# Reworked hand-off of the modulation-row staging buffer between the scalar and vector engines in the projection stage

A Trainium2 kernel in raw Bass, reviewed for correctness before it was run.

## The reference

~~~python
import math
import jax, jax.numpy as jnp
from jax import lax
import numpy as np
D_MODEL = 2048
BATCH = 1
SEQ = 256
DEPTH = 1
GRID_W = 64
CTX_LEN = 256
EPS = 1e-6
N_MOD = 6
HY_WIDTH = D_MODEL // 2
FILT_EMB = 33
FILT_BANDS = (FILT_EMB - 1) // 2
FILT_ORDER = 64
FILT_TARGET = 1e-2
FILT_DECAY_FAST = 0.3
FILT_DECAY_SLOW = 1.5
FILT_MIN_DECAY = math.log(FILT_TARGET) / FILT_DECAY_SLOW
FILT_MAX_DECAY = math.log(FILT_TARGET) / FILT_DECAY_FAST
FILT_SHIFT = 0.05
DA_HEADS = 8
DA_HEAD_DIM = 64
DA_V_DIM = 2 * DA_HEAD_DIM
DA_WIDTH = DA_HEADS * DA_V_DIM
ROPE_BASE = 10000.0
ROPE_AXIS_DIM = DA_HEAD_DIM // 2
Q_BLOCK = 128
PEER_HEADS = 8
PEER_N_KEYS = 128
PEER_N_EXPERTS = PEER_N_KEYS * PEER_N_KEYS
PEER_TOPK = 16
PEER_DK = 256
PEER_DK_HALF = PEER_DK // 2
PEER_BLOCK = 128
DA_Q_OFF = 3 * HY_WIDTH
DA_K_OFF = DA_Q_OFF + DA_HEADS * 2 * DA_HEAD_DIM
DA_V_OFF = DA_K_OFF + DA_HEADS * 2 * DA_HEAD_DIM
GATE_OFF = DA_V_OFF + DA_WIDTH
IN_COLS = GATE_OFF + 2 * D_MODEL
kernel_name = "hyena_diffattn_peer_hybrid_block"
def rmsnorm(x, g):
    xf = x.astype(jnp.float32)
    y = xf * lax.rsqrt(jnp.mean(xf * xf, axis=-1, keepdims=True) + EPS)
    return (y * g.astype(jnp.float32)).astype(x.dtype)
def modulate(h, shift, scale):
    return h * (1 + scale) + shift
def short_conv(u, w, b):
    up = jnp.pad(u, ((0, 0), (1, 1), (0, 0)))
    return up[:, :-2] * w[0] + up[:, 1:-1] * w[1] + up[:, 2:] * w[2] + b
def hyena_filter_spectrum(L, f_w1, f_b1, f_w2, f_b2, f_w3, f_b3, f_wout, f_freq):
    f32 = jnp.float32
    t = jnp.linspace(0.0, 1.0, L, dtype=f32)[:, None]
    w = 2.0 * math.pi * jnp.arange(L, dtype=f32)[:, None] / L
    bands = jnp.linspace(1e-4, FILT_BANDS - 1, FILT_BANDS, dtype=f32)[None, :]
    z = jnp.concatenate([t, jnp.cos(bands * w), -jnp.sin(bands * w)], axis=-1).astype(f_w1.dtype)
    h = jnp.sin(f_freq * (z @ f_w1 + f_b1))
    h = jnp.sin(f_freq * (h @ f_w2 + f_b2))
    h = jnp.sin(f_freq * (h @ f_w3 + f_b3))
    h = (h @ f_wout).astype(f32)
    deltas = jnp.abs(jnp.linspace(FILT_MIN_DECAY, FILT_MAX_DECAY, HY_WIDTH, dtype=f32))
    window = jnp.exp(-t * deltas[None, :]) + FILT_SHIFT
    h_fwd = h[:, :HY_WIDTH] * window
    h_bwd = h[:, HY_WIDTH:] * window
    k = jnp.concatenate([h_fwd, jnp.zeros((1, HY_WIDTH), f32), h_bwd[1:][::-1]], axis=0)
    return jnp.fft.rfft(k, axis=0)
def fft_long_conv(u, k_spec, bias):
    L = u.shape[1]
    uf = jnp.fft.rfft(u.astype(jnp.float32), n=2 * L, axis=1)
    y = jnp.fft.irfft(uf * k_spec[None], n=2 * L, axis=1)[:, :L]
    return (y + u.astype(jnp.float32) * bias.astype(jnp.float32)).astype(u.dtype)
def hyena_mix(p_hy, conv_w, conv_b, f_w1, f_b1, f_w2, f_b2, f_w3, f_b3, f_wout, f_freq, bias):
    L = p_hy.shape[1]
    z = short_conv(p_hy, conv_w, conv_b)
    v, x1, x0 = jnp.split(z, 3, axis=-1)
    k_spec = hyena_filter_spectrum(L, f_w1, f_b1, f_w2, f_b2, f_w3, f_b3, f_wout, f_freq)
    return x0 * fft_long_conv(v * x1, k_spec, bias)
def split_qkv(p):
    B, L, _ = p.shape
    q = p[..., DA_Q_OFF:DA_K_OFF].reshape(B, L, DA_HEADS, 2, DA_HEAD_DIM)
    k = p[..., DA_K_OFF:DA_V_OFF].reshape(B, L, DA_HEADS, 2, DA_HEAD_DIM)
    v = p[..., DA_V_OFF:GATE_OFF].reshape(B, L, DA_HEADS, DA_V_DIM)
    return q, k, v
def rope_axis(xa, pos):
    half = ROPE_AXIS_DIM // 2
    inv = ROPE_BASE ** (-jnp.arange(0, half, dtype=jnp.float32) / half)
    ang = pos.astype(jnp.float32)[:, None] * inv[None, :]
    cos = jnp.cos(ang)[None, :, None, None, :].astype(xa.dtype)
    sin = jnp.sin(ang)[None, :, None, None, :].astype(xa.dtype)
    x1, x2 = xa[..., :half], xa[..., half:]
    return jnp.concatenate([x1 * cos - x2 * sin, x2 * cos + x1 * sin], axis=-1)
def rope2d(x, row_pos, col_pos):
    return jnp.concatenate([rope_axis(x[..., :ROPE_AXIS_DIM], row_pos),
                            rope_axis(x[..., ROPE_AXIS_DIM:], col_pos)], axis=-1)
def diff_attend(q, k, v, lam):
    s = jnp.einsum('bqhcd,bkhcd->bhcqk', q, k).astype(jnp.float32) * (DA_HEAD_DIM ** -0.5)
    p = jax.nn.softmax(s, axis=-1)
    a = (p[:, :, 0] - lam * p[:, :, 1]).astype(v.dtype)
    return jnp.einsum('bhqk,bkhe->bqhe', a, v)
def diff_head_out(o, subln, lam_init):
    B, L = o.shape[:2]
    return (rmsnorm(o, subln) * (1.0 - lam_init)).reshape(B, L, DA_WIDTH)
def merge_branches(y_hy, y_da, gates, w_hy_out, w_da_out, w_o):
    g_hy, g_da = jnp.split(gates, 2, axis=-1)
    m = jax.nn.sigmoid(g_hy) * (y_hy @ w_hy_out) + jax.nn.sigmoid(g_da) * (y_da @ w_da_out)
    return m @ w_o
def peer(h, w_q, keys, u_tab, v_tab):
    B, L, D = h.shape
    hb = h.reshape(-1, PEER_BLOCK, D)
    def block(hx):
        n = hx.shape[0]
        q = (hx @ w_q).reshape(n, PEER_HEADS, 2, PEER_DK_HALF)
        s = jnp.einsum('nhpd,phkd->nhpk', q, keys)
        sv, si = lax.top_k(s, PEER_TOPK)
        cand_s = (sv[:, :, 0, :, None] + sv[:, :, 1, None, :]).reshape(n, PEER_HEADS, PEER_TOPK * PEER_TOPK)
        cand_i = (si[:, :, 0, :, None] * PEER_N_KEYS + si[:, :, 1, None, :]).reshape(n, PEER_HEADS, PEER_TOPK * PEER_TOPK)
        top_s, top_p = lax.top_k(cand_s, PEER_TOPK)
        idx = jnp.take_along_axis(cand_i, top_p, axis=-1)
        g = jax.nn.softmax(top_s.astype(jnp.float32), axis=-1)
        act = jax.nn.gelu(jnp.einsum('nd,nhkd->nhk', hx, u_tab[idx]), approximate=False)
        wgt = (g * act.astype(jnp.float32)).astype(hx.dtype)
        return jnp.einsum('nhk,nhkd->nd', wgt, v_tab[idx])
    return lax.map(block, hb).reshape(B, L, D)
def setup_inputs(seed: int = 0) -> dict:
    key = jax.random.key(seed)
    ks = jax.random.split(key, 32)
    f32 = jnp.float32
    D, C = D_MODEL, HY_WIDTH
    def nrm(k, shape, scale):
        return jax.random.normal(k, shape, f32) * scale
    return {
        "x": nrm(ks[0], (BATCH, SEQ, D), 1.0),
        "c": nrm(ks[1], (BATCH, D), 1.0),
        "ctx": nrm(ks[2], (BATCH, CTX_LEN, D), 1.0),
        "c_ctx": nrm(ks[3], (D,), 1.0),
        "w_mod": nrm(ks[4], (DEPTH, D, N_MOD * D), 0.5 * D ** -0.5),
        "b_mod": nrm(ks[5], (DEPTH, N_MOD * D), 0.01),
        "norm_pre_mix": 1.0 + nrm(ks[6], (DEPTH, D), 0.05),
        "norm_post_mix": 1.0 + nrm(ks[7], (DEPTH, D), 0.05),
        "norm_pre_ffn": 1.0 + nrm(ks[8], (DEPTH, D), 0.05),
        "norm_post_ffn": 1.0 + nrm(ks[9], (DEPTH, D), 0.05),
        "w_in": nrm(ks[10], (DEPTH, D, IN_COLS), D ** -0.5),
        "hy_conv_w": nrm(ks[11], (DEPTH, 3, 3 * C), 3 ** -0.5),
        "hy_conv_b": nrm(ks[12], (DEPTH, 3 * C), 0.01),
        "filt_w1": nrm(ks[13], (DEPTH, FILT_EMB, FILT_ORDER), FILT_EMB ** -0.5),
        "filt_b1": nrm(ks[14], (DEPTH, FILT_ORDER), 0.1),
        "filt_w2": nrm(ks[15], (DEPTH, FILT_ORDER, FILT_ORDER), FILT_ORDER ** -0.5),
        "filt_b2": nrm(ks[16], (DEPTH, FILT_ORDER), 0.1),
        "filt_w3": nrm(ks[17], (DEPTH, FILT_ORDER, FILT_ORDER), FILT_ORDER ** -0.5),
        "filt_b3": nrm(ks[18], (DEPTH, FILT_ORDER), 0.1),
        "filt_w_out": nrm(ks[19], (DEPTH, FILT_ORDER, 2 * C), 0.1 * FILT_ORDER ** -0.5),
        "filt_freq": 1.0 + nrm(ks[20], (DEPTH, FILT_ORDER), 0.05),
        "hy_bias": nrm(ks[21], (DEPTH, C), 0.1),
        "da_lambda": nrm(ks[22], (DEPTH, 4, DA_HEAD_DIM), 0.1),
        "da_subln": 1.0 + nrm(ks[23], (DEPTH, DA_V_DIM), 0.05),
        "w_hy_out": nrm(ks[24], (DEPTH, C, D), C ** -0.5),
        "w_da_out": nrm(ks[25], (DEPTH, DA_WIDTH, D), DA_WIDTH ** -0.5),
        "w_o": nrm(ks[26], (DEPTH, D, D), D ** -0.5),
        "peer_w_q": nrm(ks[27], (DEPTH, D, PEER_HEADS * PEER_DK), D ** -0.5),
        "peer_keys": nrm(ks[28], (DEPTH, 2, PEER_HEADS, PEER_N_KEYS, PEER_DK_HALF), PEER_DK_HALF ** -0.5),
        "peer_u": nrm(ks[29], (DEPTH, PEER_N_EXPERTS, D), D ** -0.5),
        "peer_v": nrm(ks[30], (DEPTH, PEER_N_EXPERTS, D), D ** -0.5),
    }
def reference(x, c, ctx, c_ctx, w_mod, b_mod, norm_pre_mix, norm_post_mix, norm_pre_ffn, norm_post_ffn,
              w_in, hy_conv_w, hy_conv_b, filt_w1, filt_b1, filt_w2, filt_b2, filt_w3, filt_b3,
              filt_w_out, filt_freq, hy_bias, da_lambda, da_subln, w_hy_out, w_da_out, w_o,
              peer_w_q, peer_keys, peer_u, peer_v):
    B, T, D = x.shape
    rows = T // GRID_W
    row_pos = jnp.repeat(jnp.arange(rows, dtype=jnp.int32), GRID_W)
    col_pos = jnp.tile(jnp.arange(GRID_W, dtype=jnp.int32), rows)
    n_blocks = T // Q_BLOCK
    cx = ctx
    for l in range(DEPTH):
        last = l == DEPTH - 1
        mod_lat = (jax.nn.silu(c) @ w_mod[l] + b_mod[l]).reshape(B, 1, N_MOD, D)
        mod_ctx = (jax.nn.silu(c_ctx) @ w_mod[l] + b_mod[l]).reshape(1, 1, N_MOD, D)
        sh1, sc1, g1, sh2, sc2, g2 = [mod_lat[:, :, i] for i in range(N_MOD)]
        csh1, csc1, cg1, csh2, csc2, cg2 = [mod_ctx[:, :, i] for i in range(N_MOD)]
        hy_args = (hy_conv_w[l], hy_conv_b[l], filt_w1[l], filt_b1[l], filt_w2[l], filt_b2[l],
                   filt_w3[l], filt_b3[l], filt_w_out[l], filt_freq[l], hy_bias[l])
        lam_init = 0.8 - 0.6 * math.exp(-0.3 * l)
        lam_p = da_lambda[l].astype(jnp.float32)
        lam = jnp.exp(jnp.sum(lam_p[0] * lam_p[1])) - jnp.exp(jnp.sum(lam_p[2] * lam_p[3])) + lam_init
        u_lat = modulate(rmsnorm(x, norm_pre_mix[l]), sh1, sc1)
        u_ctx = modulate(rmsnorm(cx, norm_pre_mix[l]), csh1, csc1)
        p_lat = u_lat @ w_in[l]
        p_ctx = u_ctx @ w_in[l]
        y_hy = hyena_mix(p_lat[..., :DA_Q_OFF], *hy_args)
        q_lat, k_lat, v_lat = split_qkv(p_lat)
        q_lat = rope2d(q_lat, row_pos, col_pos)
        k_lat = rope2d(k_lat, row_pos, col_pos)
        q_ctx, k_ctx, v_ctx = split_qkv(p_ctx)
        k_all = jnp.concatenate([k_ctx, k_lat], axis=1)
        v_all = jnp.concatenate([v_ctx, v_lat], axis=1)
        q_blocks = q_lat.reshape(B, n_blocks, Q_BLOCK, DA_HEADS, 2, DA_HEAD_DIM).swapaxes(0, 1)
        o_blocks = lax.map(lambda qb: diff_attend(qb, k_all, v_all, lam), q_blocks)
        o_lat = o_blocks.swapaxes(0, 1).reshape(B, T, DA_HEADS, DA_V_DIM)
        y_da = diff_head_out(o_lat, da_subln[l], lam_init)
        mix_lat = merge_branches(y_hy, y_da, p_lat[..., GATE_OFF:], w_hy_out[l], w_da_out[l], w_o[l])
        x = x + g1 * rmsnorm(mix_lat, norm_post_mix[l])
        if not last:
            y_hy_c = hyena_mix(p_ctx[..., :DA_Q_OFF], *hy_args)
            y_da_c = diff_head_out(diff_attend(q_ctx, k_ctx, v_ctx, lam), da_subln[l], lam_init)
            mix_ctx = merge_branches(y_hy_c, y_da_c, p_ctx[..., GATE_OFF:], w_hy_out[l], w_da_out[l], w_o[l])
            cx = cx + cg1 * rmsnorm(mix_ctx, norm_post_mix[l])
        h_lat = modulate(rmsnorm(x, norm_pre_ffn[l]), sh2, sc2)
        x = x + g2 * rmsnorm(peer(h_lat, peer_w_q[l], peer_keys[l], peer_u[l], peer_v[l]), norm_post_ffn[l])
        if not last:
            h_ctx = modulate(rmsnorm(cx, norm_pre_ffn[l]), csh2, csc2)
            cx = cx + cg2 * rmsnorm(peer(h_ctx, peer_w_q[l], peer_keys[l], peer_u[l], peer_v[l]), norm_post_ffn[l])
    return x
_drawn_inputs = setup_inputs
def setup_inputs(seed=0):
    import zlib
    import numpy as np
    out = dict(_drawn_inputs(seed))
    spreads = {}
    factors = {'norm_post_ffn': 3.797, 'hy_conv_b': 3.23, 'da_lambda': 3.0}
    for name, (base, spread) in spreads.items():
        noise = np.random.default_rng([zlib.crc32(name.encode()), seed]).standard_normal(out[name].shape)
        drawn = base * np.exp(spread * noise) if base else spread * noise
        out[name] = __import__('jax').numpy.asarray(drawn.astype(out[name].dtype))
    for name, factor in factors.items():
        out[name] = (out[name] * factor).astype(out[name].dtype)
    return out
~~~

## The kernel before

This version passed the check below.

Parts that the change does not touch are left out, as marked.

~~~python
from contextlib import ExitStack
import math
import numpy as np
import concourse.bass as bass
from concourse import mybir
F32 = mybir.dt.float32
U32 = mybir.dt.uint32
I32 = mybir.dt.int32
ALU = mybir.AluOpType
ACT = mybir.ActivationFunctionType
AX = mybir.AxisListType
P = 128
ARENA_KB = 204
D = 2048
SEQ = 256
CTX = 256
TT = SEQ // P
KD = D // P
C = D // 2
KC = C // P
GRID_W = 64
EPS = 1e-6
HEADS = 8
HD = 64
KV = CTX + SEQ
Q_OFF = 3 * C
K_OFF = Q_OFF + C
V_OFF = K_OFF + C
GATE_OFF = V_OFF + C
IN_COLS = GATE_OFF + 2 * D
N_MOD = 6
LAM_INIT = 0.8 - 0.6 * math.exp(0.0)
FILT_EMB = 33
FILT_ORDER = 64
PEER_HEADS = 8
N_KEYS = 128
N_EXPERTS = N_KEYS * N_KEYS
TOPK = 16
DK_HALF = 128
HP = 2 * PEER_HEADS
N = 512
KH = 8
RING = 4
SLOTS = 16
LOWEST = -3.0e38
TWO_PI_HI = 6.28125
TWO_PI_LO = 2.0 * math.pi - 6.28125
ROUND = 1.5 * 2.0 ** 23
MODULATE_END = 2 * (2 * D // N)
PROJECT_END = MODULATE_END + 2 * (2 * C // N) + 2 * (4 * C // N)
ATTEND_END = PROJECT_END + 2 * (2 * D // N)
BRANCH_END = ATTEND_END + 2 * (D // N)
OUT_END = BRANCH_END + 2 * (D // N)
ALL_END = OUT_END + 2 * (D // N)
V_C, V_CCTX, V_NORM, V_BSH, V_BSC = 0, 16, 32, 48, 64
def constants():
# ... lines 57 to 69 left out
    window_b[0] = 0.0
    half = HD // 4
    inv = 10000.0 ** (-np.arange(half, dtype=f64) / half)
    row = np.repeat(np.arange(SEQ // GRID_W), GRID_W)[:, None] * inv
    col = np.tile(np.arange(GRID_W), SEQ // GRID_W)[:, None] * inv
# ... lines 75 to 77 left out
    return {
# ... lines 79 to 82 left out
        "k_iota": f(np.tile(np.arange(TOPK), (P, 1))),
# ... lines 84 to 114 left out
class Chain:
    def __init__(self, eng, sem, base=0):
        self.eng, self.sem, self.base, self.n = eng, sem, base, 0
    def link(self, ins, then=None):
# ... lines 119 to 121 left out
        if then is not None:
            self.eng.sem_inc(then, 1)
def rsqrt(nc, ch, x, y, tmp):
    ch.link(nc.vector.tensor_scalar(tmp.bitcast(I32), x.bitcast(I32), 1, None, ALU.logical_shift_right))
# ... lines 126 to 131 left out
def build(nc, io, out):
    with ExitStack() as whole:
        def sem(name):
            return whole.enter_context(nc.semaphore(name))
        def scratch(name, shape):
            return nc.dram_tensor(name, shape, F32).ap()
        mod_rows = scratch("mod_rows", (4, D))
        filt_spec = scratch("filt_spec", (P, 4, C))
        shifted = scratch("shifted", (SEQ + 2, 3 * C))
        psA = whole.enter_context(nc.psum_tensor("psA", [P, 4, N], F32))
        psB = whole.enter_context(nc.psum_tensor("psB", [P, 4, N], F32))
        arena = whole.enter_context(nc.sbuf_tensor("arena", [P, ARENA_KB * 256], F32))
        ident = whole.enter_context(nc.sbuf_tensor("ident", [P, P], F32))
        ones = whole.enter_context(nc.sbuf_tensor("ones", [P, 1], F32))
        cols = whole.enter_context(nc.sbuf_tensor("cols", [P, 80], F32))
        small = whole.enter_context(nc.sbuf_tensor("small", [P, 8 + 4 * HD], F32))
# ... lines 148 to 281 left out
            def _(pe):
                pe.wait_ge(s_con, 16)
                pe.wait_ge(s_silu, 1)
                nc.tensor.transpose(psB[:, 2, 0:80], vecs[0:80, :], ident[0:80, 0:80]).then_inc(s_cols, 1)
                pe.wait_ge(s_flt, 16 * 12)
                nc.tensor.matmul(psB[0:FILT_ORDER, 3, 0:SEQ], fw1[:], zT[:], start=True, stop=True).then_inc(s_fp, 1)
                for layer in range(2):
                    pe.wait_ge(s_fs, layer + 1)
                    nc.tensor.matmul(psB[0:FILT_ORDER, 3, 0:SEQ], fw23[:, layer, :], feat[:, layer % 2, :],
                                     start=True, stop=True).then_inc(s_fp, 1)
                for i in range(4):
                    pe.wait_ge(s_norm, i + 1)
                    for kq in range(4):
                        n = 4 * i + kq
                        if n >= 2:
                            pe.wait_ge(s_xe, n - 1)
                        for k in range(4 * kq, 4 * kq + 4):
                            m = nc.tensor.transpose(psB[:, n % 2, (k % 4) * P:(k % 4) * P + P],
                                                    xin[:, i, k * P:(k + 1) * P], ident[:])
                        m.then_inc(s_xt, 1)
                pe.wait_ge(s_fs, 3)
                pe.wait_ge(s_xe, 16)
                for t in range(TT):
                    if t:
                        pe.wait_ge(s_hf, 4)
                    for j in range(4):
                        m = nc.tensor.matmul(psB[:, j, :], feat[:, 0, t * P:(t + 1) * P], fwout[:, j * N:(j + 1) * N],
                                             start=True, stop=True)
                        m.then_inc(s_wo2, 1)
                pe.wait_ge(s_colsb, 1)
                for j in range(8):
                    for hf in range(2):
                        n = 2 * j + hf
                        gemm_half(pe, n, [lambda k, hf=hf: cols[:, hf * KH + k:hf * KH + k + 17:16]])
                    if j == 1:
                        pe.wait_ge(s_hf, 8)
                        for part in range(4):
                            for nh in range(2):
                                q = 2 * part + nh
                                if q >= 4:
                                    pe.wait_ge(s_spe, q - 3)
                                f0 = (part % 2) * P
                                for t in range(TT):
                                    m = nc.tensor.matmul(psB[:, q % 4, :], dft[:, part // 2, t, f0:f0 + P],
                                                         filt[:, part // 2, t, nh * N:(nh + 1) * N],
                                                         start=(t == 0), stop=(t == TT - 1))
                                m.then_inc(s_sp, 1)
                pe.wait_ge(a_free, 8)
                pe.wait_ge(s_spe, 8)
                for j in range(2 * KD):
                    m = nc.tensor.transpose(psB[:, 0, 2 * j:2 * j + 2], mod_row[:, j * P:(j + 1) * P], ident[0:2, 0:2])
                m.then_inc(s_mt, 1)
            @block.vector
            def _(v):
                ch = Chain(v, s_v1)
                v.wait_ge(s_cols, 1)
                nc.vector.tensor_copy(cols[:, 0:80], psB[:, 2, 0:80]).then_inc(s_colsb, 1)
                def sine_argument(layer):
                    v.wait_ge(s_flt, 16 * 12)
                    v.wait_ge(s_fp, layer + 1)
                    ch.link(nc.vector.tensor_scalar(arg[:, 0, :], psB[0:FILT_ORDER, 3, 0:SEQ], fcol[:, layer:layer + 1],
                                                    fcol[:, 3:4], ALU.add, ALU.mult))
                    ch.link(nc.vector.tensor_scalar(arg[:, 1, :], arg[:, 0, :], 0.5 / math.pi, ROUND, ALU.mult, ALU.add))
                    ch.link(nc.vector.tensor_scalar(arg[:, 1, :], arg[:, 1, :], -ROUND, None, ALU.add))
                    ch.link(nc.vector.scalar_tensor_tensor(arg[:, 0, :], arg[:, 1, :], -TWO_PI_HI, arg[:, 0, :], ALU.mult, ALU.add))
                    ch.link(nc.vector.scalar_tensor_tensor(arg[:, 0, :], arg[:, 1, :], -TWO_PI_LO, arg[:, 0, :], ALU.mult, ALU.add))
                    nc.vector.tensor_scalar(arg[:, 0, :], arg[:, 0, :], 3.1415925, -3.1415925, ALU.min, ALU.max).then_inc(s_fa, 1)
                sine_argument(0)
                for i in range(4):
                    v.wait_ge(s_x[i], 16)
                    ch.link(nc.vector.tensor_tensor_reduce(spec[:, 0:2, :].rearrange("p a c -> p (a c)"), xin[:, i, :],
                                                           xin[:, i, :], 1.0, 0.0, ALU.mult, ALU.add, rstd[:, i:i + 1]))
                    ch.link(nc.vector.tensor_scalar(rstd[:, i:i + 1], rstd[:, i:i + 1], 1.0 / D, EPS, ALU.mult, ALU.add))
                    rsqrt(nc, ch, rstd[:, i:i + 1], rtmp[:, 0:1], rtmp[:, 1:2])
                    nc.vector.tensor_scalar(xin[:, i, :], xin[:, i, :], rtmp[:, 0:1], None, ALU.mult).then_inc(s_norm, 1)
                    if i < 2:
                        sine_argument(i + 1)
                for t in range(TT):
                    v.wait_ge(s_win, 32 * (t + 1))
                    for nh in range(2):
                        cs = slice(nh * N, (nh + 1) * N)
                        v.wait_ge(s_wo2, 4 * t + nh + 3)
                        ch.link(nc.vector.tensor_tensor(window[:, 1, cs], psB[:, 2 + nh, :], window[:, 1, cs], ALU.mult))
                        ch.link(nc.vector.tensor_tensor(window[:, 0, cs], psB[:, nh, :], window[:, 0, cs], ALU.mult))
                        nc.vector.tensor_tensor(filt[:, 0, t, cs], window[:, 0, cs], window[:, 1, cs], ALU.add).then_inc(s_hf, 1)
                        nc.vector.tensor_tensor(filt[:, 1, t, cs], window[:, 1, cs], window[:, 0, cs], ALU.subtract).then_inc(s_hf, 1)
                    if t == 0:
                        v.wait_ge(s_hf, 4)
                        ch.link(nc.vector.tensor_tensor(filt[0:1, 0, 0, :], filt[0:1, 0, 0, :], bias_row[:], ALU.add))
                for j in range(8):
                    v.wait_ge(a_full, j + 1)
                    nc.vector.tensor_copy(mod_row[:, j * N:(j + 1) * N], psA[0:2, j % 4, :]).then_inc(a_free, 1)
                v.wait_ge(s_mt, 1)
                mc = psB[:, 0, 0:4 * KD].rearrange("p (j r) -> p j r", r=2)
                for r in range(2):
                    ch.link(nc.vector.tensor_tensor(shift[:, r, :], mc[:, 0:KD, r], cols[:, V_BSH:V_BSH + KD], ALU.add))
                    ch.link(nc.vector.tensor_tensor(gain[:, r, :], mc[:, KD:2 * KD, r], cols[:, V_BSC:V_BSC + KD], ALU.add))
                    ch.link(nc.vector.scalar_tensor_tensor(gain[:, r, :], gain[:, r, :], 1.0, cols[:, V_NORM:V_NORM + KD],
                                                           ALU.add, ALU.mult))
                v.wait_ge(s_xe, 16)
                for r, dst in ((0, uT), (1, uctxT)):
                    for k in range(KD):
                        nc.vector.tensor_scalar(dst[:, k, :], dst[:, k, :], gain[:, r, k:k + 1], shift[:, r, k:k + 1],
                                                ALU.mult, ALU.add).then_inc(s_mod, 1)
        with ExitStack() as st:
            p_in = at(152, TT, N)
            p_prev = at(156, TT, N)
            p_next = at(160, TT, N)
            taps = at(164, 3, N)
            tap_bias = at(170, N)
            t_tmp = at(172, TT, N)
            z_tmp = at(176, TT, N)
            wm = at(180, 2, 2, C)
            acc = at(196, 2, C)
            rope = at(180, 2, TT, HD)
            H_CHUNKS = 3 * C // N
            KV_CHUNKS = 2 * C // N
            VECS = 4
            s_wm = [sem("s_wm0"), sem("s_wm1")]
            s_wmu, s_acc, s_mrow, s_mcopy = sem("s_wmu"), sem("s_acc"), sem("s_mrow"), sem("s_mcopy")
            s_mout = [sem("s_mout0"), sem("s_mout1")]
            s_zero, s_zout, s_pout, s_shift, s_taps, s_conv = (sem("s_zero"), sem("s_zout"), sem("s_pout"),
                                                               sem("s_shift"), sem("s_taps"), sem("s_conv"))
            s_rope, s_v2, s_v2m = sem("s_rope"), sem("s_v2"), sem("s_v2m")
            block = st.enter_context(nc.Block())
            first_bank = place[MODULATE_END][0]
            kv_bank = first_bank
            hy_bank = kv_bank + KV_CHUNKS * 2 * TT
            q_bank = hy_bank + H_CHUNKS * TT
            @block.sync
            def _(sp):
                n = MODULATE_END + RING
                for i in range(8 * VECS * 2):
                    vec, half, kp = i // 16, (i // 8) % 2, i % 8
                    if i >= 2:
                        sp.wait_ge(s_wmu, i - 1)
                    col = (2 + vec) * D + half * C
                    sp.dma_start(wm[:, i % 2, :, :],
                                 io["w_mod"][0, 2 * kp * P:2 * (kp + 1) * P, col:col + C].rearrange("(k p) n -> p k n", p=P)
                                 ).then_inc(s_wm[i % 2], 16)
                    if i % 8 == 7:
                        stream(sp, n, n + 1)
                        n += 1
                stream(sp, n, PROJECT_END + RING)
            @block.scalar
            def _(act):
                def evacuate(bank, dst):
                    act.wait_ge(a_full, bank + 1)
                    return nc.scalar.activation(dst, psA[:, bank % 4, :], ACT.Copy).then_inc(a_free, 1)
                def mod_row_out(i):
                    act.wait_ge(s_mrow, i + 1)
                    nc.scalar.activation(acc[0:1, i % 2, :], psB[0:1, 2 * (i % 2):2 * (i % 2) + 2, :].rearrange("p a n -> p (a n)"),
                                         ACT.Copy).then_inc(s_mcopy, 1)
                    act.wait_ge(s_mcopy, i + 1)
                    act.dma_start(mod_rows[i // 2:i // 2 + 1, (i % 2) * C:(i % 2 + 1) * C], acc[0:1, i % 2, :]).then_inc(s_mout[i % 2], 16)
                for j in range(KV_CHUNKS):
                    dst = (k_all, v_all)[j // 2]
                    for i in range(2 * TT):
                        evacuate(kv_bank + 2 * TT * j + i, dst[:, i, (j % 2) * N:(j % 2 + 1) * N])
                    if j:
                        mod_row_out(2 * j - 2)
                        mod_row_out(2 * j - 1)
                for j in range(H_CHUNKS):
                    if j:
                        act.wait_ge(s_conv, j)
                        act.wait_ge(s_pout, 16 * j)
                    for t in range(TT):
                        evacuate(hy_bank + TT * j + t, p_in[:, t, :])
                    if j == 0:
                        mod_row_out(2 * KV_CHUNKS - 2)
                        mod_row_out(2 * KV_CHUNKS - 1)
                for j in range(C // N):
                    for t in range(TT):
                        evacuate(q_bank + TT * j + t, q_lat[:, t, j * N:(j + 1) * N])
                for half in range(2):
                    act.wait_ge(s_mout[half], 16 * VECS)
            @block.gpsimd
            def _(pool):
                nc.gpsimd.memset(z_tmp[0:3, :, :], 0.0).then_inc(s_zero, 1)
                pool.wait_ge(s_zero, 1)
                zeros = z_tmp[0:3, :, :].rearrange("p t n -> p (t n)")
                pool.dma_start(shifted[0, :].rearrange("(a n) -> a n", n=C), zeros).then_inc(s_zout, 16)
                pool.dma_start(shifted[SEQ + 1, :].rearrange("(a n) -> a n", n=C), zeros).then_inc(s_zout, 16)
                pool.wait_ge(s_zout, 32)
                for j in range(H_CHUNKS):
                    cs = slice(j * N, (j + 1) * N)
                    if j:
                        pool.wait_ge(s_conv, j)
                    pool.dma_start(taps, io["hy_conv_w"][0, :, cs].partition_broadcast(P)).then_inc(s_taps, 16)
                    pool.dma_start(tap_bias, io["hy_conv_b"][0, cs].partition_broadcast(P)).then_inc(s_taps, 16)
                    pool.wait_ge(a_free, hy_bank + TT * (j + 1))
                    pool.dma_start(shifted[1:SEQ + 1, cs].rearrange("(t p) n -> p t n", p=P), p_in).then_inc(s_pout, 16)
                    pool.wait_ge(s_pout, 16 * (j + 1))
                    pool.dma_start(p_prev, shifted[0:SEQ, cs].rearrange("(t p) n -> p t n", p=P)).then_inc(s_shift, 16)
                    pool.dma_start(p_next, shifted[2:SEQ + 2, cs].rearrange("(t p) n -> p t n", p=P)).then_inc(s_shift, 16)
                    if j == 0:
                        pool.wait_ge(s_acc, 2 * VECS)
                        pool.dma_start(rope[:, 0, :, :], io["k_rope_cos"].rearrange("(t p) d -> p t d", p=P)).then_inc(s_rope, 16)
                        pool.dma_start(rope[:, 1, :, :], io["k_rope_sin"].rearrange("(t p) d -> p t d", p=P)).then_inc(s_rope, 16)
            @block.tensor
            def _(pe):
                def token_tile(src, t, half):
                    return lambda k: src[:, half * KH + k, t * P:(t + 1) * P]
                def mod_sum(i):
                    pe.wait_ge(s_acc, i + 1)
                    if i >= 2:
                        pe.wait_ge(s_mcopy, i - 1)
                    for q in range(2):
                        last = nc.tensor.matmul(psB[0:1, 2 * (i % 2) + q, :], ones[:], acc[:, i % 2, q * N:(q + 1) * N],
                                                start=True, stop=True)
                    last.then_inc(s_mrow, 1)
                n = MODULATE_END
                for j in range(KV_CHUNKS):
                    for half in range(2):
                        gemm_half(pe, n, [token_tile(uT, t, half) for t in range(TT)]
                                  + [token_tile(uctxT, t, half) for t in range(TT)])
                        n += 1
                    if j:
                        mod_sum(2 * j - 2)
                        mod_sum(2 * j - 1)
                for j in range(H_CHUNKS + C // N):
                    for half in range(2):
                        gemm_half(pe, n, [token_tile(uT, t, half) for t in range(TT)])
                        n += 1
                    if j == 0:
                        mod_sum(2 * KV_CHUNKS - 2)
                        mod_sum(2 * KV_CHUNKS - 1)
            @block.vector
            def _(v):
                MOD_LINKS = KD
                with v.Fori(0, VECS) as vec:
                    for half in range(2):
                        ch = Chain(v, s_v2m, (2 * vec + half) * MOD_LINKS)
                        for kp in range(8):
                            v.wait_ge(s_wm[kp % 2], (vec * 8 + half * 4 + kp // 2 + 1) * 16)
                            if kp == 0:
                                v.wait_ge(s_mout[half], vec * 16)
                            for j in range(2):
                                k = 2 * kp + j
                                if k == 0:
                                    ins = nc.vector.tensor_scalar(acc[:, half, :], wm[:, 0, 0, :], cols[:, 0:1], None, ALU.mult)
                                else:
                                    ins = nc.vector.scalar_tensor_tensor(acc[:, half, :], wm[:, kp % 2, j, :], cols[:, k:k + 1],
                                                                         acc[:, half, :], ALU.mult, ALU.add)
                                ch.link(ins)
                            v.sem_inc(s_wmu, 1)
                        assert ch.n == MOD_LINKS
                        v.sem_inc(s_acc, 1)
                ch = Chain(v, s_v2)
                def rotate(x, t):
                    heads = x.rearrange("p (h d) -> p h d", d=HD)
                    quarter = HD // 4
                    halves_ = lambda a: a.rearrange("p (h a b i) -> p h a b i", a=2, b=2, i=quarter)
                    one, two = (a.rearrange("p t n -> p (t n)") for a in (z_tmp, t_tmp))
                    cos = rope[:, 0, t, :].unsqueeze(1).broadcast_to((P, 2 * HEADS, HD))
                    ch.link(nc.vector.tensor_tensor(one.rearrange("p (h d) -> p h d", d=HD), heads, cos, ALU.mult))
                    for b in range(2):
                        sin = rope[:, 1, t, :].rearrange("p (a b i) -> p a b i", a=2, b=2)[:, :, b, :]
                        sin = sin.unsqueeze(1).broadcast_to((P, 2 * HEADS, 2, quarter))
                        ch.link(nc.vector.tensor_tensor(halves_(two)[:, :, :, b, :], halves_(x)[:, :, :, 1 - b, :], sin, ALU.mult))
                    ch.link(nc.vector.tensor_tensor(x, one, two, ALU.add))
                def over_tiles(w):
                    return w.unsqueeze(1).broadcast_to((P, TT, N))
                for j in range(H_CHUNKS):
                    cs = slice((j % 2) * N, (j % 2 + 1) * N)
                    v.wait_ge(s_taps, 32 * (j + 1))
                    v.wait_ge(s_shift, 32 * (j + 1))
                    ch.link(nc.vector.tensor_tensor(z_tmp, p_in, over_tiles(taps[:, 1, :]), ALU.mult))
                    for other, w in ((p_prev, 0), (p_next, 2)):
                        ch.link(nc.vector.tensor_tensor(t_tmp, other, over_tiles(taps[:, w, :]), ALU.mult))
                        ch.link(nc.vector.tensor_tensor(z_tmp, z_tmp, t_tmp, ALU.add))
                    bias = over_tiles(tap_bias)
                    if j // 2 == 0:
                        ch.link(nc.vector.tensor_tensor(hy_u[:, :, cs], z_tmp, bias, ALU.add))
                    elif j // 2 == 1:
                        ch.link(nc.vector.tensor_tensor(z_tmp, z_tmp, bias, ALU.add))
                        ch.link(nc.vector.tensor_tensor(hy_u[:, :, cs], hy_u[:, :, cs], z_tmp, ALU.mult))
                    else:
                        ch.link(nc.vector.tensor_tensor(hy_x0[:, :, cs], z_tmp, bias, ALU.add))
                    v.sem_inc(s_conv, 1)
                    if j == 2:
                        v.wait_ge(s_rope, 32)
                        for t in range(TT):
                            rotate(k_all[:, t, :], t)
                v.wait_ge(a_free, q_bank + TT * (C // N))
                for t in range(TT):
                    rotate(q_lat[:, t, :], t)
        neg_lam = small[:, 0:1]
        with ExitStack() as st:
            spec = at(152, 4, C)
            dft = at(168, 2, TT, SEQ)
            idft = at(172, 2, TT, SEQ)
            y_re = at(176, TT, C)
            y_im = hy_u
            tmp = at(184, 2, N)
            lam_in = small[:, 8:8 + 4 * HD].rearrange("p (a d) -> p a d", a=4)
            lam_sum = small[:, 1:3]
            lam_exp = small[:, 3:5]
            s_spec, s_lam, s_lsum, s_lexp = sem("s_spec"), sem("s_lam"), sem("s_lsum"), sem("s_lexp")
            s_uf, s_prod, s_kt, s_kte, s_inv, s_yt, s_yt_e, s_y = (
                sem("s_uf"), sem("s_prod"), sem("s_kt"), sem("s_kte"), sem("s_inv"), sem("s_yt"), sem("s_yt_e"), sem("s_y"))
            s_v3 = sem("s_v3")
            block = st.enter_context(nc.Block())
            @block.scalar
            def _(act):
                act.dma_start(dft[:, 0, :, :], io["k_cos"].rearrange("(t p) f -> p t f", p=P)).then_inc(s_spec, 16)
                act.dma_start(dft[:, 1, :, :], io["k_sin"].rearrange("(t p) f -> p t f", p=P)).then_inc(s_spec, 16)
                act.dma_start(spec, filt_spec).then_inc(s_spec, 16)
                act.dma_start(idft[:, 0, :, :], io["k_icos"].rearrange("(t p) f -> p t f", p=P)).then_inc(s_spec, 16)
                act.dma_start(idft[:, 1, :, :], io["k_isin"].rearrange("(t p) f -> p t f", p=P)).then_inc(s_spec, 16)
                act.dma_start(small[:, 8:8 + 4 * HD], io["da_lambda"][0].rearrange("a d -> (a d)").partition_broadcast(P)).then_inc(s_lam, 16)
                for h in range(HEADS):
                    act.wait_ge(s_kt, 2 * h + 1)
                    nc.scalar.activation(kT[:, h, :], psA[:, (2 * h) % 4, :], ACT.Copy).then_inc(s_kte, 1)
                    act.wait_ge(s_kt, 2 * h + 2)
                    nc.scalar.activation(qT[:, h, :], psA[:, (2 * h + 1) % 4, 0:SEQ], ACT.Copy).then_inc(s_kte, 1)
                for n in range(2 * TT):
                    act.wait_ge(s_yt, n + 1)
                    t, kq = n // 2, n % 2
                    nc.scalar.activation(y_hyT[:, 4 * kq:4 * kq + 4, t * P:(t + 1) * P],
                                         psA[:, n, :].rearrange("p (k t) -> p k t", k=4), ACT.Copy).then_inc(s_yt_e, 1)
                act.wait_ge(s_lsum, 1)
                nc.scalar.activation(lam_exp, lam_sum, ACT.Exp).then_inc(s_lexp, 1)
            @block.tensor
            def _(pe):
                pe.wait_ge(s_spec, 80)
                for nh, ps in ((0, psA), (1, psB)):
                    for part in range(4):
                        f0 = (part % 2) * P
                        for t in range(TT):
                            last = nc.tensor.matmul(ps[:, part, :], dft[:, part // 2, t, f0:f0 + P],
                                                    hy_u[:, t, nh * N:(nh + 1) * N], start=(t == 0), stop=(t == TT - 1))
                    last.then_inc(s_uf, 1)
                pe.wait_ge(s_prod, 1)
                for h in range(HEADS):
                    if h >= 2:
                        pe.wait_ge(s_kte, 2 * h - 3)
                    for t in range(2 * TT):
                        last = nc.tensor.transpose(psA[:, (2 * h) % 4, t * P:(t + 1) * P], k_all[:, t, h * P:(h + 1) * P], ident[:])
                    last.then_inc(s_kt, 1)
                    if h >= 2:
                        pe.wait_ge(s_kte, 2 * h - 2)
                    for t in range(TT):
                        last = nc.tensor.transpose(psA[:, (2 * h + 1) % 4, t * P:(t + 1) * P], q_lat[:, t, h * P:(h + 1) * P], ident[:])
                    last.then_inc(s_kt, 1)
                pe.wait_ge(s_prod, 2)
                for t in range(TT):
                    for nh in range(2):
                        for f in range(TT):
                            nc.tensor.matmul(psB[:, 2 * t + nh, :], idft[:, 0, f, t * P:(t + 1) * P],
                                             y_re[:, f, nh * N:(nh + 1) * N], start=(f == 0), stop=False)
                        for f in range(TT):
                            last = nc.tensor.matmul(psB[:, 2 * t + nh, :], idft[:, 1, f, t * P:(t + 1) * P],
                                                    y_im[:, f, nh * N:(nh + 1) * N], start=False, stop=(f == TT - 1))
                        last.then_inc(s_inv, 1)
                pe.wait_ge(s_kte, 2 * HEADS)
                for n in range(2 * TT):
# ... lines 639 to 645 left out
            def _(v):
                ch = Chain(v, s_v3)
                for nh, ps in ((0, psA), (1, psB)):
                    v.wait_ge(s_uf, 2)
                    cs = slice(nh * N, (nh + 1) * N)
                    for f in range(TT):
# ... lines 652 to 657 left out
                        ch.link(nc.vector.tensor_tensor(y_im[:, f, cs], tmp[:, 0, :], tmp[:, 1, :], ALU.subtract))
                    v.sem_inc(s_prod, 1)
                v.wait_ge(s_lam, 16)
                for i in range(2):
                    ch.link(nc.vector.tensor_tensor_reduce(tmp[:, 0, 0:HD], lam_in[:, 2 * i, :], lam_in[:, 2 * i + 1, :],
                                                           1.0, 0.0, ALU.mult, ALU.add, lam_sum[:, i:i + 1]))
                v.sem_inc(s_lsum, 1)
                for t in range(TT):
                    for nh in range(2):
# ... lines 667 to 673 left out
        with ExitStack() as st:
# ... lines 675 to 687 left out
            SCALE = HD ** -0.5
# ... lines 689 to 766 left out
        with ExitStack() as st:
# ... lines 768 to 792 left out
            CH = D // N
            ROWS = [(0, 2, "norm_post_mix", g1_row), (1, 3, None, shift_row), (2, 4, "norm_pre_ffn", gain_row),
# ... lines 795 to 799 left out
            def _(pool):
                used = 0
                for r, b, norm, dst in ROWS:
                    if r == 0:
                        pool.wait_ge(a_full, m_bank + 4 * CH - TT)
                    if r == 1:
                        pool.wait_ge(s_m, TT * CH)
                    pool.dma_start(dst, mod_rows[r].partition_broadcast(P)).then_inc(s_rdst[r], 16)
                    if used:
                        pool.wait_ge(s_rowd, used)
# ... lines 810 to 863 left out
            def _(pe):
                def part(src, t, half=0):
                    return lambda k: src[:, half * KH + k, t * P:(t + 1) * P]
                def turn(src, t, c0, bank):
                    for k in range(4):
# ... lines 869 to 889 left out
                for j in range(CH):
                    for half in range(2):
                        gemm_half(pe, n, [part(mT, t, half) for t in range(TT)])
                        n += 1
                    if j == 0:
# ... lines 895 to 920 left out
                for j in range(CH):
                    for half in range(2):
                        gemm_half(pe, n, [part(hT, t, half) for t in range(TT)])
                        n += 1
                        if half == 0 and j:
                            score(j - 1)
                score(CH - 1)
            @block.vector
            def _(v):
                ch = Chain(v, s_v5)
                for j in range(CH):
                    cs = slice(j * N, (j + 1) * N)
                    for t in range(TT):
                        hy = m_bank + 4 * j + t
                        v.wait_ge(a_full, hy + 1)
                        ch.link(nc.vector.scalar_tensor_tensor(m[:, t, cs], gates[:, t, cs], 1.0, psA[:, hy % 4, :], ALU.add, ALU.mult))
                        v.sem_inc(a_free, 1)
                    for t in range(TT):
                        da = m_bank + 4 * j + TT + t
                        v.wait_ge(a_full, da + 1)
                        ch.link(nc.vector.scalar_tensor_tensor(da_part[:, t, :], gates[:, t, D + j * N:D + (j + 1) * N], 1.0,
                                                               psA[:, da % 4, :], ALU.add, ALU.mult))
                        v.sem_inc(a_free, 1)
                        nc.vector.tensor_tensor(m[:, t, cs], m[:, t, cs], da_part[:, t, :], ALU.add).then_inc(s_m, 1)
                loads = 0
                for r, b, norm, dst in ROWS:
# ... lines 947 to 949 left out
                    ch.link(nc.vector.tensor_tensor(dst, dst, row_tmp, ALU.add))
                    v.sem_inc(s_rowd, 1)
                    if norm:
                        loads += 1
                        v.wait_ge(s_row, 16 * loads)
                        one = 1.0 if norm == "norm_pre_ffn" else 0.0
                        ch.link(nc.vector.scalar_tensor_tensor(dst, dst, one, row_tmp, ALU.add, ALU.mult))
                        v.sem_inc(s_rowd, 1)
                v.wait_ge(s_xin, 16 * TT)
                for t in range(TT):
# ... lines 960 to 971 left out
        with ExitStack() as st:
# ... lines 973 to 1003 left out
            PAIRS = PEER_HEADS // 2
            @block.gpsimd
            def _(pool):
                pool.dma_start(iota, io["k_iota"]).then_inc(s_iota, 16)
                pool.sem_inc(s_used, SLOTS)
                with pool.Fori(0, TT * PAIRS) as pair:
                    for par in range(2):
                        head = 2 * pair + par
                        pool.wait_ge(s_row_idx, head + 1)
                        pool.sem_inc(s_gathers, 1)
                        for table in (u_tab, v_tab):
                            for j in range(TOPK):
                                pool.wait_ge(s_used, head * 2 * TOPK + (TOPK if table is v_tab else 0) + j + 1)
                                pool.sem_inc(s_gathers, 1)
                                nc.gpsimd.indirect_dma_start(
                                    out=slots[:, j, :], out_offset=None, in_=table,
# ... lines 1020 to 1031 left out
            def _(v):
                TOP_LINKS = 27
# ... lines 1034 to 1064 left out
                def multiply(head, t, par):
# ... lines 1066 to 1069 left out
                    v.wait_ge(s_used, head * 2 * TOPK + TOPK + SLOTS)
                    v.sem_inc(s_dots, 1)
                def add_up(head, par):
                    v.wait_ge(s_eg, head + 1)
# ... lines 1074 to 1085 left out
                for t in range(TT):
# ... lines 1087 to 1112 left out
                    v.wait_ge(s_vsum, end.n)
                    v.sem_inc(s_done, 1)
            @block.sync
            def _(sp):
# ... lines 1117 to 1120 left out
_INS = ["x", "c", "ctx", "c_ctx", "w_mod", "b_mod", "norm_pre_mix", "norm_post_mix", "norm_pre_ffn", "norm_post_ffn",
# ... lines 1122 to 1124 left out
def kernel(**inputs):
# ... lines 1126 to 1131 left out
    for name, a in [(n, inputs[n]) for n in _INS] + list(constants().items()):
        a = _np.ascontiguousarray(a)
        arrays[f"in_{name}_dram"] = a
        io[name] = nc.dram_tensor(f"in_{name}_dram", a.shape, _mybir.dt.from_np(a.dtype), kind="ExternalInput").ap()
    out = nc.dram_tensor("out_0_dram", (1, SEQ, D), F32, kind="ExternalOutput").ap()
# ... lines 1137 to 1140 left out
~~~

## The change

The projection stage computes four extra modulation vectors in eight half-rows, staged through the two-slot buffer `acc`. The change replaces the two per-half DMA completion semaphores with one DMA semaphore that only the scalar engine waits on, plus a slot counter `s_mfree`. The counter starts with two credits and gains one each time a half-row has reached DRAM. The vector engine's runtime loop then takes the slots by a single running index.

~~~diff
--- before.py
+++ after.py
@@ -398,9 +398,9 @@
             KV_CHUNKS = 2 * C // N
             VECS = 4
             s_wm = [sem("s_wm0"), sem("s_wm1")]
             s_wmu, s_acc, s_mrow, s_mcopy = sem("s_wmu"), sem("s_acc"), sem("s_mrow"), sem("s_mcopy")
-            s_mout = [sem("s_mout0"), sem("s_mout1")]
+            s_mout, s_mfree = sem("s_mout"), sem("s_mfree")
             s_zero, s_zout, s_pout, s_shift, s_taps, s_conv = (sem("s_zero"), sem("s_zout"), sem("s_pout"),
                                                                sem("s_shift"), sem("s_taps"), sem("s_conv"))
             s_rope, s_v2, s_v2m = sem("s_rope"), sem("s_v2"), sem("s_v2m")
             block = st.enter_context(nc.Block())
@@ -424,17 +424,20 @@
                         n += 1
                 stream(sp, n, PROJECT_END + RING)
             @block.scalar
             def _(act):
+                act.sem_inc(s_mfree, 2)
                 def evacuate(bank, dst):
                     act.wait_ge(a_full, bank + 1)
                     return nc.scalar.activation(dst, psA[:, bank % 4, :], ACT.Copy).then_inc(a_free, 1)
                 def mod_row_out(i):
                     act.wait_ge(s_mrow, i + 1)
                     nc.scalar.activation(acc[0:1, i % 2, :], psB[0:1, 2 * (i % 2):2 * (i % 2) + 2, :].rearrange("p a n -> p (a n)"),
                                          ACT.Copy).then_inc(s_mcopy, 1)
                     act.wait_ge(s_mcopy, i + 1)
-                    act.dma_start(mod_rows[i // 2:i // 2 + 1, (i % 2) * C:(i % 2 + 1) * C], acc[0:1, i % 2, :]).then_inc(s_mout[i % 2], 16)
+                    act.dma_start(mod_rows[i // 2:i // 2 + 1, (i % 2) * C:(i % 2 + 1) * C], acc[0:1, i % 2, :]).then_inc(s_mout, 16)
+                    act.wait_ge(s_mout, 16 * (i + 1))
+                    act.sem_inc(s_mfree, 1)
                 for j in range(KV_CHUNKS):
                     dst = (k_all, v_all)[j // 2]
                     for i in range(2 * TT):
                         evacuate(kv_bank + 2 * TT * j + i, dst[:, i, (j % 2) * N:(j % 2 + 1) * N])
@@ -452,10 +455,8 @@
                         mod_row_out(2 * KV_CHUNKS - 1)
                 for j in range(C // N):
                     for t in range(TT):
                         evacuate(q_bank + TT * j + t, q_lat[:, t, j * N:(j + 1) * N])
-                for half in range(2):
-                    act.wait_ge(s_mout[half], 16 * VECS)
             @block.gpsimd
             def _(pool):
                 nc.gpsimd.memset(z_tmp[0:3, :, :], 0.0).then_inc(s_zero, 1)
                 pool.wait_ge(s_zero, 1)
@@ -514,9 +515,9 @@
                         ch = Chain(v, s_v2m, (2 * vec + half) * MOD_LINKS)
                         for kp in range(8):
                             v.wait_ge(s_wm[kp % 2], (vec * 8 + half * 4 + kp // 2 + 1) * 16)
                             if kp == 0:
-                                v.wait_ge(s_mout[half], vec * 16)
+                                v.wait_ge(s_mfree, 2 * vec + half + 1)
                             for j in range(2):
                                 k = 2 * kp + j
                                 if k == 0:
                                     ins = nc.vector.tensor_scalar(acc[:, half, :], wm[:, 0, 0, :], cols[:, 0:1], None, ALU.mult)
~~~

## The check

The check is the build for the chip, then a run in the instruction-level simulator with its race detector on. The run must end, and the outputs must be finite and agree with the reference within bounds. The ways it can end:

A. it passes
B. a data race: two accesses to the same memory (SBUF, PSUM or DRAM) that nothing orders, a PSUM bank conflict among them
C. a semaphore race: a wait that different increments can meet, or an increment or clear that is not ordered with a wait and can change what the wait sees
D. deadlock or hang: instructions wait on each other for ever, whether the build finds the cycle, the simulator stops, or the run times out
E. NaN or inf turns up in an output or on the way
F. wrong values: finite, but they differ from the reference by more than the check allows
G. a read of memory that was never written or still holds another tile's data, or an access out of bounds
H. the build refuses the kernel: no space, an operand or instruction that the hardware rules do not allow, or a check of the builder such as low-precision accumulation
I. the chip stops the program with an error

## The review, before the run

The change touches the reuse of `acc[:, half, :]` and the drain of the `mod_rows` writes. Let i = 2·vec + half run from 0 to 7.

**Credit count against waits.** `act.sem_inc(s_mfree, 2)` gives 2, and each `mod_row_out(i)` adds 1 after its DMA. The vector engine waits with `v.wait_ge(s_mfree, 2 * vec + half + 1)`, which is i + 1.
- For i = 0 and i = 1 the thresholds 1 and 2 are met by the opening credits. Both slots are unused then.
- For i = 2 the threshold 3 needs exactly `mod_row_out(0)`, the last user of slot 0.
- In general i − 1 calls must be done, the last being `mod_row_out(i-2)`, the last user of the same slot.
- For i = 7 the threshold is 8, which needs rows 0 to 5. The final value is 10.

No trip is off by one, and the condition matches the old `vec * 16` on `s_mout[half]`.

**Order on `acc`.** The vector engine writes `acc`, then raises `s_acc` after its chained links. PE waits `s_acc`, reads, and raises `s_mrow`. ACT waits `s_mrow`, overwrites partition 0, waits `s_mcopy`, and starts the DMA. It then waits `act.wait_ge(s_mout, 16 * (i + 1))` and only then does `act.sem_inc(s_mfree, 1)`. A sequencer increment does not prove that earlier engine work finished. Here both the activation and the DMA have been waited for explicitly, so the increment carries the PE read, the ACT write and the DMA read.

**Semaphore race on `s_mout`.** One semaphore now serves eight DMAs, which would be unsafe with two in flight. The wait inside `mod_row_out` stops the next from being issued until the previous has given its full 16, so the partial counts of two transfers never mix.

**Semaphore race on `s_mfree`.** All increments come from ACT's sequencer in program order, nothing clears it, and only the vector engine waits. Each threshold above 2 is reached by one definite increment. An opening credit by `sem_inc` already appears in `pool.sem_inc(s_used, SLOTS)`.

**Deadlock.** ACT now stalls for each row DMA before further evacuations. That DMA waits on no engine once issued, so the stall is finite. The vector engine for row i waits on row i − 2, while ACT for row i waits on row i. PE's `mod_sum(i)` waits `s_mcopy` at i − 1. This order is acyclic and unchanged. The SP interleave of `wm` loads with `stream(sp, n, n + 1)` depends on ring slots PE frees, and PE calls `mod_sum` in the same places as before. With `KV_CHUNKS` = 4, rows 0–1, 2–3, 4–5 and 6–7 are emitted on both ACT and PE at matching points.

**Removed final waits.** The two waits for `16 * VECS` are gone. `mod_row_out(7)` waits for 128 = 16·8, so every write to `mod_rows` has landed before ACT leaves the block. The later reads of `mod_rows[r]` and reuse of the arena remain ordered.

**Psum and aliasing.** `psB` pairs still alternate under `s_mcopy`. `rope` overlays `wm`, not `acc`, and still waits `s_acc` at 2·VECS. `psA` evacuation counts are unchanged, only later.

**Build.** Two semaphores replace two, so the total is the same. `2 * vec + half + 1` has the shape of expressions already used in that loop, such as the `Chain` base. One extra register expression is small beside the chain waits.

**Numerics and layout.** No data instruction, access pattern or dtype changes.

The place deserving least trust is the pairing of the two opening credits with the register-valued wait. The trip-by-trip count above closes it. What remains is a builder or detector objection to the scalar-engine `sem_inc`, or a use of the old `s_mout` list in code not shown.

Chances: A 95%, B 1%, C 1.5%, D 1%, E 0.2%, F 0.3%, G 0.2%, H 0.6%, I 0.2%.

Forecast: A.

## The result

The version passed the check.

## Why

The pass rests on three things: the slot count, what each credit stands for, and the drain of the `mod_rows` writes. Number the half-rows i = 2·vec + half, from 0 to 7.

**The slot count.** ACT opens with `act.sem_inc(s_mfree, 2)`, and each `mod_row_out` adds one. The vector engine waits for `2 * vec + half + 1`, which is i + 1. Rows 0 and 1 pass on the opening credits, each into a slot that this stage has not used yet. Row 2 needs 3, so `mod_row_out(0)` must have ended. Row 7 needs 8, so rows 0 to 5 must have ended. In every case the last row required is i − 2, the previous user of `acc[:, i % 2, :]`.

One opening credit more would have let row 2 start on slot 0 with nothing to show that row 0 was out, a data race on `acc`. With no opening credits, the vector engine would stand at its wait for 1 before row 0. ACT would stand in `mod_row_out(0)` at `act.wait_ge(s_mrow, i + 1)`, ahead of the only increment that could release the vector engine. Each would wait for the other for ever. Both slips are not run.

**What a credit stands for.** The credit comes from ACT's sequencer, so it proves only what ACT has waited for before it. Three waits come first:
- `act.wait_ge(s_mrow, i + 1)` shows that PE has read the slot.
- `act.wait_ge(s_mcopy, i + 1)` shows that ACT's own write to partition 0 is done.
- `act.wait_ge(s_mout, 16 * (i + 1))` shows that the DMA has read the slot and landed in DRAM.

Without the last wait the credit could arrive while the DMA was still reading the slot, and the vector engine could overwrite it (not run).

**One DMA semaphore for eight transfers.** Two transfers in flight on one semaphore can fill a threshold with their partial counts, as the Trainium skill's "DMA: Bandwidth & Descriptors" page says. Here ACT waits for the full count inside `mod_row_out`, so the next transfer is issued only after the previous one has landed. The old code kept one transfer in flight per half by another route: the vector engine could not refill a slot until that half's semaphore had reached `vec * 16`.

**The removed final waits.** The old loop waited for `16 * VECS` on each half at the end of ACT's block. Now `mod_row_out(7)` waits for 16·8 = 128, which covers all eight writes. The later loads from `mod_rows[r]` therefore find finished rows.

**Progress.** ACT and PE handle rows 0–1, 2–3 and 4–5 after KV chunks 1, 2 and 3, and rows 6–7 after the first hyena chunk. The vector engine needs only rows 0 to 5 from ACT to finish its loop, and the convolution follows that loop. The new DMA wait can delay ACT's later evacuations, but the transfer depends on no engine once it has been issued.

The evidence does not settle whether the change saves or costs time. It also does not show whether the old two-semaphore form had any drawback, since that form passed as well.

## On a chip

A simulator pass leaves open the cost of ACT waiting for eight small row writes: the Trainium skill's "DMA: Bandwidth & Descriptors" page gives a roughly fixed cost of about 2 µs per DMA, mostly the wait for the write receipt. The ordering itself rests on full completion counts in the code rather than on timing. No chip run is shown.

## The review in hindsight

The review forecast A, and the result agrees. The deciding step was the running index i = 2·vec + half: threshold i + 1 against two opening credits means that, from row 2 on, rows 0 to i − 2 are done, and row i − 2 is the previous user of the same slot.

It also separated a sequencer increment from proof that earlier work had finished, and then named the explicit waits that supply the proof. The check of the removed final waits, 128 = 16·8, closed the other place where deleted lines could have left a write in flight.

The point it trusted least, the opening credits paired with a register-valued wait, held. Its doubt about a leftover use of the `s_mout` list in lines not shown is answered by the pass.

## What to carry to other kernels

When per-slot semaphores become one credit counter, write the threshold as a function of the running index and check that it names the previous user of the same slot, with the opening credits equal to the number of slots and the credits given in the order in which the slots are used. List what the engine has waited for, or completed by an explicit drain, before it gives a credit from its sequencer, because of the engine's earlier compute and DMAs the increment carries only that. If several DMAs come to share one semaphore, make sure that only one is in flight or that each wait needs the full count of all those that can have been issued by the time it passes. When final waits are deleted, find the remaining waits that cover every transfer, the last one included.
